# A change to a kernel

A Trainium2 kernel in raw Bass. Each change is traced through the code before it is run; then its result is given, and at the end why.

## The inputs

From the reference program:

~~~python
D_MODEL = 1024
BATCH = 1
SEQ = 512
DEPTH = 1
CTX_LEN = 256
GRID_W = 64
EPS = 1e-6
N_ATTN_HEADS = 8
ATTN_DH = 64
ATTN_DV = 2 * ATTN_DH
ATTN_QK_DIM = N_ATTN_HEADS * 2 * ATTN_DH
ATTN_V_DIM = N_ATTN_HEADS * ATTN_DV
ATTN_SCALE = ATTN_DH ** -0.5
ATTN_QBLOCK = 128
ROPE_THETA = 10000.0
ROPE_AXIS_DIM = ATTN_DH // 2
D_SSD = D_MODEL
SSD_HEADDIM = 64
SSD_HEADS = D_SSD // SSD_HEADDIM
SSD_GROUPS = 4
SSD_HPG = SSD_HEADS // SSD_GROUPS
SSD_STATE = 128
SSD_CONV_W = 3
SSD_CHUNK = 64
XBC_DIM = D_SSD + 2 * SSD_GROUPS * SSD_STATE
IN_SPLITS = (ATTN_QK_DIM, 2 * ATTN_QK_DIM, 2 * ATTN_QK_DIM + ATTN_V_DIM, 2 * ATTN_QK_DIM + ATTN_V_DIM + D_SSD, 2 * ATTN_QK_DIM + ATTN_V_DIM + D_SSD + XBC_DIM, 2 * ATTN_QK_DIM + ATTN_V_DIM + D_SSD + XBC_DIM + 2 * SSD_HEADS)
IN_COLS = IN_SPLITS[-1] + 2 * D_MODEL
N_EXPERTS = 64
EXPERT_FF = 256
SHARED_FF = 256
TOP_K = 8
N_EXPERT_GROUPS = 8
TOPK_GROUPS = 4
ROUTED_SCALE = 2.5
MOE_BLOCK = 128
DEPTH_2 = 2
N_MIXERS = 2
def setup_inputs(seed=0):
    out = dict(first_inputs(seed))
    for name, value in second_inputs(seed + 1).items():
        if name != "x":
            out[name + "_2"] = value
    return out
def setup_inputs(seed=0):
    import zlib
    import numpy as np
    out = dict(_drawn_inputs(seed))
    spreads = {}
    factors = {'lam_k2': 2.834,
     'd_skip': 2.707,
     'attn_norm_2': 2.748,
     'ffn_norm_2': 2.686,
     'a_q_norm_2': 8.0,
     'a_k_norm_2': 8.0,
     'b_gate_bias_f_2': 4.282,
     'b_gate_bias_b_2': 3.745,
     'b_out_norm_2': 6.084}
    for name, (base, spread) in spreads.items():
        noise = np.random.default_rng([zlib.crc32(name.encode()), seed]).standard_normal(out[name].shape)
        drawn = base * np.exp(spread * noise) if base else spread * noise
        out[name] = jnp.asarray(drawn.astype(out[name].dtype))
    for name, factor in factors.items():
        out[name] = (out[name] * factor).astype(out[name].dtype)
    return out
~~~

## The kernel

This version passes the check below. Parts that the changes do not touch are left out, as marked.

~~~python
from collections import Counter
from contextlib import ExitStack
import concourse.bass as bass
from concourse import mybir
from concourse.alu_op_type import AluOpType as ALU
ACT = mybir.ActivationFunctionType
AX = mybir.AxisListType
F32 = mybir.dt.float32
F32R = mybir.dt.float32r
BF16 = mybir.dt.bfloat16
I32 = mybir.dt.int32
U32 = mybir.dt.uint32
P = 128
D = 1024
KT = D // P
T = 512
TC = 256
TA = T + TC
TT = T // P
AT = TA // P
# ... lines 21 to 23 left out
E_N, E_F = 64, 256
# ... lines 25 to 53 left out
VEC = {}
def _cols():
    at = 0
    for name, n in [("cc", 16), ("b_ada", 48), ("g_pre_mix", 8), ("g_post_mix", 8), ("g_pre_ffn", 8),
# ... lines 58 to 60 left out
        VEC[name] = (at, n)
        at += n
    return at
NVEC = _cols()
CONSTS = ["ident", "ones", "pair", "triu", "tril", "triu_strict", "gtriu", "gtril"]
# ... lines 66 to 79 left out
BLOCK2_SEMS = (
    "dil_proj", "dil_proj_hi", "dil_proj_lo", "gla_proj", "gla_proj_hi", "gla_proj_lo",
    "dil_bias", "dil_cos", "dil_evac", "dil_exp", "dil_half", "dil_ln", "dil_o", "dil_out", "dil_prob",
    "dil_pv", "dil_qn", "dil_recip", "dil_rstd", "dil_scores", "dil_sin", "dil_ss", "dil_turn",
    "dil_turned", "gla_attn", "gla_b", "gla_diff", "gla_eb", "gla_ekend", "gla_enb", "gla_k", "gla_kend",
    "gla_kturn", "gla_kturned", "gla_kv", "gla_last", "gla_masked", "gla_o", "gla_omm", "gla_q", "gla_state", "gla_summed",
    "gla_zeroed", "lg_ln", "lg_out", "lg_rstd", "lg_silu", "lg_sq", "lg_sums", "lin_abs", "lin_evac",
    "lin_exp", "lin_gate", "lin_ln", "lin_raw", "lin_z", "lin_zt",
    "ff0_gated", "ff0_prod", "ff1_gated", "ff1_prod", "fn_sq", "fn_acc", "fn_hi", "fn_lo", "fn_ss", "fn_ln", "fn_rs",
    "gla_otok", "gla_oturn", "lin_ones", "lin_w", "lin_v", "lin_cols", "lin_cols_ln", "lin_cols_rs", "lg_r",
    "ff0_value", "ff0_silu", "ff0_hid_hi", "ff0_hid_lo", "ff0_down", "ff0_down_sum",
    "ff1_value", "ff1_silu", "ff1_hid_hi", "ff1_hid_lo", "ff1_down", "ff1_down_sum",
)
MOE_SEMS = tuple(name + s for name in ("moe_turn", "moe_x_free", "moe_xt_hi", "moe_xt", "moe_silu", "moe_hid",
                                       "moe_hidt", "moe_y", "moe_y_full") for s in "01") + (
    "moe_gu_hi", "moe_gu_lo", "moe_gu_used", "moe_d_used", "moe_hturn", "moe_x_col", "moe_y_col")
def two_blocks(nc, wstream, x_t, ctx_t, vecs, consts, rope_t, gmask_t, dmask_t, iota_t, w_dt, w_router,
               we_gu, we_down, w_z, w_gate_fb, h2, ys, x_saved, out_t, dbg, stop):
    ctx = ExitStack()
    with ctx:
# ... lines 100 to 102 left out
        def sem(name):
            if name in MOE_SEMS:
                name = BLOCK1_SEMS[6 + MOE_SEMS.index(name)]
            if name in BLOCK2_SEMS:
                name = BLOCK1_SEMS[BLOCK2_SEMS.index(name)]
            if name not in made:
                made[name] = ctx.enter_context(nc.semaphore(name))
            return made[name]
# ... lines 111 to 129 left out
        epst = sb("epst", [P, 1])
        ps = ctx.enter_context(nc.psum_tensor("ps", [P, 8, 512], F32))
        pf = ps[:, :, :].rearrange("p b n -> p (b n)")
        def bank(b, n=512, off=0):
            return pf[:, b * 512 + off:b * 512 + off + n]
        def view(at, *dims):
            n = 1
            for d in dims:
                n *= d
            ap = arena[:, at:at + n]
            if len(dims) == 2:
                return ap.rearrange("p (a b) -> p a b", b=dims[1])
            if len(dims) == 3:
                return ap.rearrange("p (a b c) -> p a b c", b=dims[1], c=dims[2])
            return ap
# ... lines 145 to 149 left out
        def split(ap, *dims):
            if len(dims) == 2:
                return ap.rearrange("p (a b) -> p a b", b=dims[1])
            return ap.rearrange("p (a b c) -> p a b c", b=dims[1], c=dims[2])
        def v(name, a=0, n=None):
            at, m = VEC[name]
            return vec[:, at + a:at + a + (m if n is None else n)]
        C = {name: cst[:, i, :] for i, name in enumerate(CONSTS)}
        XT = view(0, KT, T)
        HT = view(4096, KT, T)
        R = 8192
# ... lines 161 to 189 left out
        def chunk_hi(act, c):
# ... lines 191 to 193 left out
            act.activation(whalf(c, 0), ring[:, c % NSLOT, :], ACT.Copy).then_inc(sem("chunk_hi"), 1)
# ... lines 195 to 200 left out
        def product(pe, out, c, at, rhs, start, stop, n=P):
# ... lines 202 to 211 left out
        class Halved:
# ... lines 213 to 217 left out
            def high(self, act, i):
                act.activation(self.hi[i], self.src[i], ACT.Copy).then_inc(sem(self.name + "_hi"), 1)
# ... lines 220 to 225 left out
            def pair(self, i, tokens=slice(None)):
# ... lines 227 to 247 left out
        def ada_scalar(act):
            act.wait_ge(sem("loaded"), 32)
            act.activation(cs[:, :, :], split(v("cc"), KT, 2), ACT.Silu).then_inc(sem("ada_silu"), 1)
            load_exp_ln(act)
            act.wait_ge(sem("lam_dots"), 1)
            act.activation(small[:, 2:4], small[:, 0:2], ACT.Exp).then_inc(sem("lam_exp"), 1)
            for x, n, m in TOKENS:
                act.wait_ge(sem(("x_loaded", "ctx_loaded")[m]), 16)
                for k in range(KT):
                    if k >= 2:
                        act.wait_ge(sem("st_acc"), 7 * m + max(1, k - 2))
                    act.activation(SQS[m][k % 2], x[:, k, :], ACT.Square).then_inc(sem("st_sq"), 1)
            act.wait_ge(sem("chunk_done"), CH_ADA + 4)
            act.activation(ADA_OUT[:, 0:D], ADA_ROWS[:, 0:D], ACT.Copy).then_inc(sem("ada_rows"), 1)
            for x, n, m in TOKENS:
                act.wait_ge(sem("st_sums"), m + 1)
                act.activation(RSTD[m], bank(6 + m, n), ACT.Ln, scale=1.0 / D, bias=epst[:, :]).then_inc(sem("st_ln"), 1)
                act.wait_ge(sem("st_ln"), m + 1)
                act.activation(RSTD[m], RSTD[m], ACT.Exp, scale=-0.5).then_inc(sem("st_rs"), 1)
            act.wait_ge(sem("chunk_done"), CH_ADA + 8)
            act.activation(ADA_OUT[:, D:2 * D], ADA_ROWS[:, D:2 * D], ACT.Copy).then_inc(sem("ada_rows"), 1)
            chunk_hi(act, CH_QKV)
        def ada_tensor(pe):
# ... lines 271 to 277 left out
            for n in range(8):
# ... lines 279 to 286 left out
                if n == 6:
                    for x, w, m in TOKENS:
                        pe.wait_ge(sem("st_acc"), 7 * m + 7)
                        pe.matmul(bank(6 + m, w), C["ones"], SQ_TOTAL[m], start=True, stop=True).then_inc(sem("st_sums"), 1)
# ... lines 291 to 295 left out
            dve.tensor_tensor(fold[:, :], C["ident"][:, 0:E_N], C["ident"][:, E_N:P], ALU.add)
# ... lines 297 to 337 left out
        def norm(src, n, dst=None, scale=None, shift=None, residual=None, halves=None, phases4=False):
# ... lines 339 to 346 left out
            def scalar(act):
                load_exp_ln(act)
                for k in range(KT):
                    if k >= 2:
                        act.wait_ge(sem("norm_added"), 7 * m + max(1, k - 2))
                    act.activation(sq[k % 2], src[:, k, :], ACT.Square).then_inc(sem("norm_sq"), 1)
                act.wait_ge(sem("norm_summed"), m + 1)
                act.activation(rs, ss, ACT.Ln, scale=1.0 / D, bias=epst[:, :]).then_inc(sem("norm_ln"), 1)
                act.wait_ge(sem("norm_ln"), m + 1)
                act.activation(rs, rs, ACT.Exp, scale=-0.5).then_inc(sem("norm_rstd"), 1)
                if halves is not None:
                    for k in range(KT):
                        act.wait_ge(sem("norm_scaled"), 8 * m + k + 1)
                        act.activation(halves[0][k], tmp[k % 2], ACT.Copy).then_inc(sem("norm_out"), 1)
                elif dst is not None:
                    for k in range(KT):
                        act.wait_ge(sem("norm_scaled"), 8 * m + k + 1)
                        if shift is None:
                            act.activation(dst[:, k, :], tmp[k % 2], ACT.Copy).then_inc(sem("norm_out"), 1)
                        else:
                            act.activation(dst[:, k, :], tmp[k % 2], ACT.Identity, scale=scale(k),
                                           bias=shift(k)).then_inc(sem("norm_out"), 1)
# ... lines 369 to 371 left out
            def tensor(pe):
                pe.wait_ge(sem("norm_added"), 7 * m + 7)
                pe.matmul(ss, C["ones"], total, start=True, stop=True).then_inc(sem("norm_summed"), 1)
# ... lines 375 to 422 left out
        def swap_halves(sp, dst, src, done):
            for to in range(0, P, 32):
                at = to + 32 if to % 64 == 0 else to - 32
                sp.dma_start(dst[to:to + 32, :], src[at:at + 32, :]).then_inc(sem(done), 16)
# ... lines 427 to 466 left out
        def shifted_scalar(act, i):
# ... lines 468 to 470 left out
            act.activation(QX.src[i], QX.src[i], ACT.Identity, scale=a, bias=b).then_inc(sem("st_full_s"), 1)
# ... lines 472 to 477 left out
        def qkv_scalar(act):
# ... lines 479 to 486 left out
            for ch in range(12):
                a = acc(ch)
                act.wait_ge(sem("chunk_done"), CH_QKV + ch + 1)
                if ch < 8:
# ... lines 491 to 496 left out
                    act.activation(view(W0 + (ch % 2) * 1024, 1024), a[:, 0:1024], ACT.Copy).then_inc(sem("qk_raw"), 1)
                else:
                    act.activation(V[:, :, (ch - 8) * 256:(ch - 7) * 256], split(a, AT, 256),
                                   ACT.Copy).then_inc(sem("qk_raw"), 1)
# ... lines 501 to 552 left out
        def da_tensor(pe):
            def scores(n):
                h, qt = divmod(n, TT)
                for c in range(2):
                    if n >= 1:
                        pe.wait_ge(sem("da_exp"), 2 * (n - 1) + c + 1)
                    q = Q[64 * c:64 * c + 64, h, qt * P:qt * P + P]
                    pe.matmul(bank(2 * c), q, K[64 * c:64 * c + 64, h, 0:512], start=True, stop=True)
                    pe.matmul(bank(2 * c + 1, 256), q, K[64 * c:64 * c + 64, h, 512:TA], start=True,
                              stop=True).then_inc(sem("da_scores"), 1)
# ... lines 563 to 587 left out
            def square_sum(h):
                pe.wait_ge(sem("da_sq"), h + 1)
                pe.matmul(bank(7), C["ones"], view(SQ, 512), start=True, stop=True).then_inc(sem("da_ss"), 1)
# ... lines 591 to 603 left out
        def da_vector(dve):
            def row_max(n):
                s = SC[:, 16 * (n % 2):16 * (n % 2) + 16]
                for c in range(2):
                    dve.wait_ge(sem("da_scores"), 2 * n + c + 1)
                    dve.reduce_max(s[:, c:c + 1], pf[:, 1024 * c:1024 * c + TA], AX.X).then_inc(sem("da_max"), 1)
# ... lines 610 to 637 left out
        def da_scalar(act):
            def turned(n):
# ... lines 640 to 646 left out
                act.activation(wT(h)[:, :, qt * P:qt * P + P], split(bank(4, TA), AT, P),
                               ACT.Copy).then_inc(sem("da_turned"), 1)
            def head(h):
                act.wait_ge(sem("da_values"), h + 1)
                act.activation(view(SQ, 512), bank(6), ACT.Square).then_inc(sem("da_sq"), 1)
            def rstd(h):
                act.wait_ge(sem("da_ss"), h + 1)
                if h >= 1:
                    act.wait_ge(sem("da_head"), h)
                act.activation(view(SQ + 512, 512), bank(7), ACT.Ln, scale=1.0 / P,
                               bias=epst[:, :]).then_inc(sem("da_ln"), 1)
                act.wait_ge(sem("da_ln"), h + 1)
                act.activation(view(SQ + 512, 512), view(SQ + 512, 512), ACT.Exp, scale=-0.5).then_inc(sem("da_rstd"), 1)
            for n in range(NU):
                s = SC[:, 16 * (n % 2):16 * (n % 2) + 16]
                for c in range(2):
# ... lines 663 to 665 left out
                    act.activation(prob(n, c), pf[:, 1024 * c:1024 * c + TA], ACT.Exp, scale=0.125,
                                   bias=s[:, 2 + c:3 + c], accum_out=s[:, 4 + c:5 + c]).then_inc(sem("da_exp"), 1)
# ... lines 668 to 724 left out
        def part(a, j, base, n, lo, hi):
            at = base + j * n
            return a[:, at + lo:at + hi]
        def xbc_scalar(act):
# ... lines 729 to 740 left out
            for ch in range(8):
# ... lines 742 to 744 left out
                for j in range(2):
                    m = 2 * ch + j
                    for first, n, base in SEGS:
                        ins = act.activation(XBC[:, m, first:first + n], part(acc(ch), j, base, n, 0, n), ACT.Identity,
                                             scale=v("conv_w", 16 + m, 1), bias=v("conv_b", m, 1))
# ... lines 750 to 869 left out
        def ssd_tensor(pe):
# ... lines 871 to 882 left out
            def rows(m, q):
# ... lines 884 to 1126 left out
        def z_scalar(act):
            def square(g):
# ... lines 1129 to 1131 left out
                act.activation(ZQ[g % 2], Y[:, 2 * g:2 * g + 2, :], ACT.Square).then_inc(sem("z_sq"), 1)
            def rstd(g):
                load_exp_ln(act)
                act.wait_ge(sem("z_sums"), g + 1)
                if g >= 2:
                    act.wait_ge(sem("z_out"), g - 1)
                act.activation(ZR[g % 2], bank(6), ACT.Ln, scale=1.0 / 256, bias=epst[:, :]).then_inc(sem("z_ln"), 1)
                act.wait_ge(sem("z_ln"), g + 1)
                act.activation(ZR[g % 2], ZR[g % 2], ACT.Exp, scale=-0.5).then_inc(sem("z_rstd"), 1)
# ... lines 1141 to 1145 left out
            for g in range(4):
# ... lines 1147 to 1149 left out
                act.activation(ZS[g % 2], split(acc(g)[:, 0:1024], 2, T), ACT.Silu).then_inc(sem("z_silu"), 1)
# ... lines 1151 to 1214 left out
        def merge_scalar(act):
# ... lines 1216 to 1234 left out
            for n in range(4):
# ... lines 1236 to 1238 left out
                act.activation(MIX[:, 2 * n:2 * n + 2, :], split(acc(n)[:, 0:1024], 2, T),
                               ACT.Copy).then_inc(sem("mix_out"), 1)
# ... lines 1241 to 1346 left out
        def rt_tensor(pe):
            for k in range(KT):
                rows = slice(E_N * (k % 2), E_N * (k % 2) + E_N)
# ... lines 1350 to 1379 left out
            pe.matmul(bank(5, MAXBLK)[0:1], BECOL, C["ident"][:, 0:MAXBLK], start=True, stop=True).then_inc(sem("rt_turned"), 1)
# ... lines 1381 to 1388 left out
        def rt_scalar(act):
            act.wait_ge(sem("rt_halves"), 1)
            act.activation(LOGITS, bank(7), ACT.Copy).then_inc(sem("rt_folded"), 1)
            act.wait_ge(sem("rt_logits"), 1)
            act.activation(SCO.rearrange("p a b -> p (a b)"), bank(6, 256), ACT.Sigmoid).then_inc(sem("rt_scores"), 1)
            for q in range(8):
                act.wait_ge(sem("h2_turn"), q + 1)
                act.activation(H2TOK[:, q // 2, 512 * (q % 2):512 * (q % 2) + 512], bank(2 + 3 * (q % 2)),
                               ACT.Copy).then_inc(sem("h2_tok"), 1)
            act.wait_ge(sem("chunk_done"), CH_SH + 1)
            act.activation(SHID, split(acc(0)[:, 0:1024], 2, T), ACT.Silu).then_inc(sem("sh_silu"), 1)
# ... lines 1400 to 1528 left out
        def moe_tensor(pe):
# ... lines 1530 to 1585 left out
            for s in range(2):
                pe.wait_ge(sem(f"moe_x{s}"), 16)
                turn(s)
                pe.transpose(bank(6 + s, P), C["ident"], C["ident"]).then_inc(sem(f"moe_x_free{s}"), 1)
# ... lines 1590 to 1593 left out
        def moe_scalar(act):
            def high(s, j, loaded):
                act.wait_ge(sem(f"moe_w{s}{j}"), loaded)
                act.activation(expert_hi(s, j), expert_raw(s, j), ACT.Copy).then_inc(sem("moe_gu_hi"), 1)
            def turned(s, n):
                act.wait_ge(sem(f"moe_turn{s}"), n)
                act.activation(XBT[s][0], pf[:, 1024 * s:1024 * s + 1024], ACT.Copy).then_inc(sem(f"moe_xt_hi{s}"), 1)
# ... lines 1601 to 1603 left out
            def pair_of_blocks(i, back):
# ... lines 1605 to 1610 left out
                act.activation(HIDT[0], bank(6, 256), ACT.Copy).then_inc(sem("moe_hidt0"), 1)
# ... lines 1612 to 1616 left out
                act.activation(YO[0], pf[:, 0:1024], ACT.Copy).then_inc(sem("moe_y0"), 1)
                act.activation(small[:, 60:61], epst[:, :], ACT.Copy).then_inc(sem("moe_y_full0"), 1)
# ... lines 1619 to 1630 left out
        def moe_vector(dve):
# ... lines 1632 to 1642 left out
            def pair_of_blocks(i, back):
# ... lines 1644 to 1657 left out
                dve.tensor_copy(YO[1], pf[:, 1024:2048]).then_inc(sem("moe_y1"), 1)
                dve.tensor_copy(small[:, 61:62], epst[:, :]).then_inc(sem("moe_y_full1"), 1)
# ... lines 1660 to 1671 left out
        def moe_gpsimd(pool):
# ... lines 1673 to 1688 left out
            for s in range(2):
                pool.wait_ge(sem(f"moe_x_free{s}"), 1)
                pool.sem_inc(sem(f"moe_x_free{s}"), -1)
                gather_x(pool, slice(2 + s, 3 + s), s)
# ... lines 1693 to 1710 left out
        def gather_tensor(pe):
# ... lines 1712 to 1717 left out
            for t in range(TT):
                pe.wait_ge(sem("g_used"), 8 * t + 8)
                for j in range(KT):
                    mm = pe.matmul(bank(j, P, t * P), H2TOK[:, t, j * P:j * P + P], C["ident"], start=False,
                                   stop=(t == TT - 1), skip_group_check=True)
            chunk_done(mm)
        def gather_scalar(act):
            act.wait_ge(sem("chunk_done"), CH_SH + 3)
            for j in range(KT):
                act.activation(F[:, j, :], bank(j), ACT.Copy)
# ... lines 1728 to 1730 left out
        OD = view(R, KT, T)
        def dq(hq, g):
            return view(R + 4096 + 9216 * (hq % 2) + 3072 * g, 2, T)
        def dk(hq, g):
            return view(R + 5120 + 9216 * (hq % 2) + 3072 * g, 2, T)
# ... lines 1736 to 1744 stand in the diff
        def dil_load_gpsimd(pool):
            pool.dma_start(rope[:, :, :], rope_t[1]).then_inc(sem("dil_loaded"), 16)
            pool.dma_start(dmask, dmask_t).then_inc(sem("dil_loaded"), 16)
            pool.dma_start(WZ, w_z).then_inc(sem("dil_loaded"), 16)
            pool.dma_start(x_saved, XT).then_inc(sem("dil_loaded"), 16)
# ... lines 1750 to 1752 left out
        def acc2(n):
            return pf[:, (n % 2) * 1024:(n % 2) * 1024 + 1024]
        NH, NU_Q = 18, 16
        def dil_half(h):
            return h // NH, h % NH // 6, h % 6 // 2, h % 2
        def dil_norm(h):
            hq, g, s, j = dil_half(h)
            return None if s == 2 else 12 * hq + 4 * g + 2 * s + j
        def dil_share(u):
            x = u % NU_Q
            return range(NH * (u // NU_Q + 1) + x * NH // NU_Q, NH * (u // NU_Q + 1) + (x + 1) * NH // NU_Q)
# ... lines 1764 to 1772 stand in the diff
            n = dil_norm(h)
            if n is not None:
                sp.wait_ge(sem("dil_qn"), n + 1)
                swap_halves(sp, DSW, DQN, "dil_swapped")
        def dil_tensor(pe):
            def project(h, aside=None):
                hq, g, s, j = dil_half(h)
                c = CH_DIL + h // 2
                before = dil_norm(h - 1) if h else None
                def between(eighth):
                    if eighth == 1 and before is not None:
                        pair_sums(before, h - 1)
                    if eighth == 2 and aside is not None:
                        aside()
                if j == 0:
# ... lines 1788 to 1794 stand in the diff
                        mm = product(pe, out, c, k * 256 + j * P, (DH[0][k], DH[1][k]), k == 0, k == KT - 1)
                else:
                    for x in range(2 * KT):
                        t, k = 2 * j + x // KT, x % KT
                        if x % 2 == 0:
# ... lines 1800 to 1804 left out
                        pe.matmul(o, hi, wlo, start=False, stop=False)
                        mm = pe.matmul(o, lo, whi, start=False, stop=(k == KT - 1))
                if j == 0:
                    mm.then_inc(sem("dil_half"), 1)
                else:
# ... lines 1810 to 1853 stand in the diff
            values(LAST - 1)
            scores(LAST)
            for u in range(LAST, DU):
                if u + 1 < DU:
                    scores(u + 1)
                if u > LAST:
                    values(u - 1)
                turn(u)
            values(DU - 1)
        def dil_scalar(act):
            def evacuate(h):
# ... lines 1865 to 1871 stand in the diff
                    act.wait_ge(sem("chunk_done"), CH_DIL + h // 2 + 1)
# ... lines 1873 to 1905 stand in the diff
            for h in range(NH):
                evacuate(h)
            for u in range(LAST):
                if u:
# ... lines 1910 to 1913 left out
            turned(LAST - 1)
            for u in range(LAST, DU):
                exponent(u)
                if u > LAST:
                    turned(u - 1)
                if u in (LAST + 1, LAST + 3):
                    chunk_hi(act, CH_DILO + (u - LAST) // 2)
            turned(DU - 1)
        def dil_gpsimd(pool):
            chunk_lo(pool, CH_DIL)
            chunk_lo(pool, CH_DIL + 1)
            for h in range(4 * NH):
                n = dil_norm(h)
                if n is not None:
                    pool.wait_ge(sem("dil_qn"), n + 1)
                    if n >= 1:
                        pool.wait_ge(sem("dil_out"), n)
                    pool.tensor_tensor(DCO, DQN, rope[:, 0, :], ALU.mult).then_inc(sem("dil_cos"), 1)
# ... lines 1932 to 1938 left out
        def dil_vector(dve):
            def normed(h):
                hq, g, s, j = dil_half(h)
                n = dil_norm(h)
# ... lines 1943 to 1945 left out
                dve.scalar_tensor_tensor(DQN, DRAW, v(("a_q_norm", "a_k_norm")[s], g, 1), DRS,
                                         ALU.mult, ALU.mult).then_inc(sem("dil_qn"), 1)
            def rotated(h):
                hq, g, s, j = dil_half(h)
                n = dil_norm(h)
                dve.wait_ge(sem("dil_swapped"), 64 * (n + 1))
                dve.tensor_tensor(DSW, DSW, rope[:, 1, :], ALU.mult).then_inc(sem("dil_sin"), 1)
                dve.wait_ge(sem("dil_sin"), n + 1)
                dve.wait_ge(sem("dil_cos"), n + 1)
# ... lines 1955 to 1963 stand in the diff
                dve.wait_ge(sem("dil_exp"), u + 1)
                dve.reciprocal(s[:, 3:4], s[:, 2:3]).then_inc(sem("dil_recip"), 1)
                dve.wait_ge(sem("dil_recip"), u + 1)
                dve.tensor_scalar(DPB[score_pair(u)], DPB[score_pair(u)], s[:, 3:4], None, ALU.mult).then_inc(sem("dil_prob"), 1)
# ... lines 1968 to 1974 stand in the diff
                if dil_norm(h - 1) is not None:
                    normed(h - 1)
            for h in range(1, NH):
                step(h)
            for u in range(LAST):
# ... lines 1980 to 1985 left out
            output(LAST // 8 - 1)
            masked_max(LAST)
            for u in range(LAST, DU):
# ... lines 1989 to 1991 left out
                if u % 8 == 0 and u > LAST:
# ... lines 1993 to 1999 left out
        RCOL = small[:, 40:44]
        class Scaled:
# ... lines 2002 to 2005 left out
            def high(self, act, k):
                self.ready(act, k)
                act.activation(self.halves[0][k], XT[:, k, :], ACT.Identity, scale=self.gain(k)).then_inc(sem("fn_hi"), 1)
            def square(self, act, k):
# ... lines 2010 to 2013 left out
                act.activation(SQB[k % 2], XT[:, k, :], ACT.Square).then_inc(sem("fn_sq"), 1)
# ... lines 2015 to 2027 left out
            def pair(self, pe, k):
                pe.wait_ge(sem("fn_lo"), 8 * self.m + k + 1)
            def sums(self, pe, at):
                pe.wait_ge(sem("fn_acc"), 7 * self.m + 7)
                pe.matmul(at, C["ones"], SQ_SUM, start=True, stop=True).then_inc(sem("fn_ss"), 1)
            def rstd(self, act, at):
                act.wait_ge(sem("fn_ss"), self.m + 1)
                act.activation(RS, at, ACT.Ln, scale=1.0 / D, bias=epst[:, :]).then_inc(sem("fn_ln"), 1)
                act.wait_ge(sem("fn_ln"), self.m + 1)
                act.activation(RS, RS, ACT.Exp, scale=-0.5).then_inc(sem("fn_rs"), 1)
            def scale_ready(self, eng):
                eng.wait_ge(sem("fn_rs"), self.m + 1)
        def project_out(name, base, at, hi_at):
# ... lines 2041 to 2055 left out
            def source_high(act, k):
                act.activation(hi[k], src[:, k, :], ACT.Copy).then_inc(sem(name + "_hi"), 1)
# ... lines 2058 to 2084 left out
        def swiglu(f, base, scaled, banks_free):
# ... lines 2086 to 2130 left out
            def scalar(act, after=None, next_chunk=None):
                load_exp_ln(act)
                scaled.rstd(act, bank(7))
                for part, (first, tiles, t0) in enumerate(parts):
                    for n in range(tiles):
# ... lines 2136 to 2140 left out
                        act.activation(FHL[0][n], FU[n % 2], ACT.Copy).then_inc(S("hid_hi"), 1)
# ... lines 2142 to 2244 left out
        def lin_scalar(act):
# ... lines 2246 to 2248 left out
            act.activation(RCOL, bank(4, 4), ACT.Ln, scale=1.0 / D, bias=epst[:, :]).then_inc(sem("lin_cols_ln"), 1)
            act.wait_ge(sem("lin_cols_ln"), 1)
            act.activation(RCOL, RCOL, ACT.Exp, scale=-0.5).then_inc(sem("lin_cols_rs"), 1)
            act.wait_ge(sem("lin_cols_rs"), 1)
            for n in range(8):
# ... lines 2254 to 2256 left out
                if n == 0:
                    for i in range(8):
                        act.wait_ge(sem("lin_gate"), i + 1)
                        act.activation(LA[:, i // TT, i % TT, :], bank(6 + i % 2), ACT.Copy).then_inc(sem("lin_raw"), 1)
                    act.wait_ge(sem("lin_abs"), 1)
                    act.activation(LTMP, LTMP, ACT.Exp).then_inc(sem("lin_exp"), 1)
                    act.wait_ge(sem("lin_exp"), 1)
                    act.activation(LTMP, LTMP, ACT.Ln, bias=1.0).then_inc(sem("lin_ln"), 1)
                if n >= 4:
                    for t in range(TT):
                        ins = act.activation(LV[:, t, (n - 4) * 256:(n - 3) * 256], acc2(n)[:, t * 256:t * 256 + 256], ACT.Copy,
                                             scale=RCOL[:, t:t + 1])
# ... lines 2269 to 2348 left out
        def gla_tensor(pe):
# ... lines 2350 to 2377 left out
            def states(h):
# ... lines 2379 to 2381 left out
                for x, (d, i) in enumerate(KVS):
                    c = ORDER[d][i]
                    rows = slice(64 * (c % 2), 64 * (c % 2) + 64)
# ... lines 2385 to 2416 left out
        def gla_vector(dve):
# ... lines 2418 to 2423 left out
            def decays(h):
                for d in range(2):
# ... lines 2426 to 2432 left out
                    dve.tensor_tensor(split(KEL[d], NC, GC), BLS[:, d, :].unsqueeze(2).to_broadcast([P, NC, GC]),
                                      split(bank(d), NC, GC), ALU.subtract).then_inc(sem("gla_diff"), 1)
# ... lines 2435 to 2439 left out
            def masks(h):
                for d in range(2):
                    dve.wait_ge(sem("gla_attn"), 2 * h + d + 1)
                    dve.copy_predicated(AM[d], gmask[:, d:d + 1, :].to_broadcast([P, TT, GC]),
                                        split(bank(2 + d, 256), TT, GC)).then_inc(sem("gla_masked"), 1)
# ... lines 2445 to 2447 left out
                for odd in range(2):
                    rows = slice(64 * odd, 64 * odd + 64)
# ... lines 2450 to 2468 left out
        def gla_scalar(act):
            def exponents(h):
                for d in range(2):
                    i = 2 * h + d
                    act.wait_ge(sem("gla_diff"), i + 1)
                    act.activation(KEL[d], KEL[d], ACT.Exp).then_inc(sem("gla_ekend"), 1)
# ... lines 2475 to 2479 left out
                    act.activation(KTL[d], bank(d), ACT.Exp, scale=-1.0).then_inc(sem("gla_enb"), 1)
                    act.activation(EBL[d], bank(d), ACT.Exp).then_inc(sem("gla_eb"), 1)
            exponents(0)
            for h in range(GH):
                for d in range(2):
# ... lines 2485 to 2488 left out
                    act.activation(KET[d].rearrange("p a b -> p (a b)"), bank(4 + d), ACT.Copy).then_inc(sem("gla_kturned"), 1)
                    if h and d == 0:
                        act.activation(OG[:, 2 * h - 2:2 * h, :], split(bank(6, 1024), 2, T), ACT.Copy).then_inc(sem("gla_o"), 1)
# ... lines 2492 to 2496 left out
                act.activation(OTOK.rearrange("p a b -> p (a b)"), bank(4, 1024), ACT.Copy).then_inc(sem("gla_otok"), 1)
            act.wait_ge(sem("gla_oturn"), GH)
            act.activation(OG[:, 2 * GH - 2:2 * GH, :], split(bank(6, 1024), 2, T), ACT.Copy).then_inc(sem("gla_o"), 1)
# ... lines 2500 to 2533 left out
        def lgate_scalar(act):
            def rstd(g):
                act.wait_ge(sem("lg_sums"), g + 1)
                act.activation(LR[g], bank(6 + g % 2), ACT.Ln, scale=1.0 / 256, bias=epst[:, :]).then_inc(sem("lg_ln"), 1)
                act.wait_ge(sem("lg_ln"), g + 1)
                act.activation(LR[g], LR[g], ACT.Exp, scale=-0.5).then_inc(sem("lg_rstd"), 1)
# ... lines 2540 to 2548 left out
            for g in range(GH):
                act.activation(LSQ[g], OG[:, 2 * g:2 * g + 2, :], ACT.Square).then_inc(sem("lg_sq"), 1)
# ... lines 2551 to 2688 left out
def _tables(np):
    i = np.arange(P)
    eye = np.eye(P)
    pair = (i[:, None] // 64 == i[None, :] // 64) * 1.0
    triu = (i[:, None] <= i[None, :]) * 1.0
    mats = [eye, np.ones((P, P)), pair, triu, triu.T, triu - eye, triu * pair / 16.0, triu.T * pair / 16.0]
    consts = np.stack(mats, axis=1).astype(np.float32)
    def cs(ang):
        ang = np.concatenate([ang, ang, ang, ang], axis=-1)
        sign = np.where(np.arange(P) % 64 < 32, -1.0, 1.0)[:, None]
        return np.stack([np.cos(ang).T, sign * np.sin(ang).T], axis=1).astype(np.float32)
    t = np.arange(T, dtype=np.float32)
    inv1 = np.float32(10000.0) ** (-np.arange(0, 32, 2, dtype=np.float32) / np.float32(32))
    ang1 = np.concatenate([np.floor(t / 64)[:, None] * inv1, (t % 64)[:, None] * inv1], axis=-1)
    inv2 = np.float32(10000.0) ** (-np.arange(32, dtype=np.float32) / np.float32(32))
    phased = np.arange(T).reshape(P, 4).T.reshape(-1)
    ang2 = t[phased][:, None] * inv2[None, :]
    s, q = i[:, None] % 64, np.arange(64)[None, :]
    gmask = np.stack([s <= q, s > q], axis=1).astype(np.uint32)
    big = np.float32(-1e30)
# ... lines 2709 to 2715 stand in the diff
    import numpy as np
    import concourse.bacc as bacc
    from concourse.bass_utils import run_bass_kernel_spmd as launch
    g = {n: np.asarray(a) for n, a in inputs.items()}
    def feat(a):
# ... lines 2721 to 2725 left out
    def ffn(gu, down):
        gu, out, t0 = chunks(gate_up(gu)), [], 0
        for n in FF_PARTS:
            b = down[t0 * P:(t0 + n) * P].reshape(n, P, 2, 4, P)
            first, last = b[:, :, 0].transpose(0, 2, 1, 3), b[:, :, 1].transpose(2, 0, 1, 3)
            b = np.concatenate([first.reshape(-1, P, P), last.reshape(-1, P, P)]).reshape(-1, 16, P, P)
            out += [gu[t0:t0 + n], b.transpose(0, 2, 1, 3).reshape(-1, P, CHW)]
            t0 += n
        return np.concatenate(out)
# ... lines 2735 to 2738 left out
    merge = np.stack([w.reshape(D, 4, 256) for w in (wg[:, :D], wa, wg[:, D:], wsd)], axis=2).reshape(D, -1)
# ... lines 2740 to 2749 left out
    wstream = np.concatenate(stream, axis=0)
# ... lines 2751 to 2766 left out
    consts, rope1, rope2, gmask, dmask = _tables(np)
# ... lines 2768 to 2794 left out
~~~

## The check

Each version is built for the chip and then run in the instruction-level simulator with its race detector on. The run must end, and the outputs must be finite and agree with the reference within bounds. A version can fail by a data race, a semaphore race, a deadlock, NaN or inf, wrong values, a read of memory that it has not written, or a refusal by the build. The simulator fills memory that was never written with NaN and refuses most reads of bytes that still belong to an earlier tile.

## Change 1, to the kernel above

~~~diff
--- before.py
+++ after.py
@@ -1736,9 +1736,9 @@
         def dv(hq, g):
             return view(R + 6144 + 9216 * (hq % 2) + 3072 * g, TT, 256)
         DH = (rounded_rows(R + 22528, KT), rounded_rows(4096, KT))
-        DRAW, DQN, DCO, DSQ, DRS = (view(R + 26624 + 512 * b, T) for b in range(5))
-        DSW = view(R + 32256, T)
-        dmask = split(view(R + 29184, 1536).bitcast(BF16), 4, TA)
+        DRAW, DQN, DCO, DSQ, DRS = (view(at, T) for at in (R + 26624, R + 27136, R + 27648, R + 28160, R + 33280))
+        DSW = view(R + 32768, T)
+        dmask = view(R + 28672, 1664).bitcast(BF16)
         DPB = [view(R + 30720, TA), view(R + 4096, TA)]
         DPT = [view(R + 31488, AT, P), view(R + 4096 + TA, AT, P)]
         WZ = wrt[:, :, :].rearrange("p a b -> p (a b)")[:, 0:KT * 48]
@@ -1764,9 +1764,19 @@
         LAST = 3 * NU_Q
         DU = 4 * NU_Q
         def dil_unit(u):
-            return u // NU_Q, (u // 4) % 4, u % 4
-        def score_bank(u):
-            return 5 * score_pair(u)
+            return u // NU_Q, 2 * (u // 8 % 2) + u % 2, u % 8 // 2
+        def local_first(u):
+            return u < LAST and u % 2 == 1
+        def score_at(u):
+            return bank(6, TA) if u >= LAST and u % 2 else pf[:, u % 2 * TA:u % 2 * TA + TA]
+        def score_main(u):
+            return score_at(u)[:, 256:TA] if local_first(u) else score_at(u)[:, 0:512]
+        def score_local(u, g):
+            at = (0 if local_first(u) else 512) + P * (g - 1)
+            return score_at(u)[:, at:at + P]
+        def dil_mask(u):
+            at = TA * dil_unit(u)[2] + (0 if local_first(u) else 256)
+            return dmask[:, at:at + TA]
         def score_pair(u):
             return 1 if u >= LAST and u % 2 else 0
         def dil_swap(sp, h):
@@ -1788,7 +1798,9 @@
                     halves_ready(pe, c)
                 if h >= 2:
                     pe.wait_ge(sem("dil_evac"), h - 1)
-                out = bank(5 + h % 2)
+                    if dil_norm(h - 2) is not None:
+                        pe.wait_ge(sem("dil_ln"), dil_norm(h - 2) + 1)
+                out = bank(6 + h % 2)
                 if s < 2:
                     for k in range(KT):
                         between(k)
@@ -1810,44 +1822,62 @@
                     chunk_done(mm)
             def pair_sums(n, h):
                 pe.wait_ge(sem("dil_evac"), h + 1)
-                if n >= 1:
-                    pe.wait_ge(sem("dil_ln"), n)
-                pe.matmul(bank(7), C["pair"], DSQ, start=True, stop=True).then_inc(sem("dil_ss"), 1)
-            def scores(u):
+                pe.matmul(bank(6 + h % 2), C["pair"], DSQ, start=True, stop=True).then_inc(sem("dil_ss"), 1)
+            def main(u):
                 hq, hl, r = dil_unit(u)
-                rows, j, b = slice(64 * (hl % 2), 64 * (hl % 2) + 64), hl // 2, score_bank(u)
+                rows, j = slice(64 * (hl % 2), 64 * (hl % 2) + 64), hl // 2
+                return pe.matmul(score_main(u), dq(hq, 0)[rows, j, r * P:r * P + P], dk(hq, 0)[rows, j, :], start=True,
+                                 stop=True)
+            def local(u):
+                hq, hl, r = dil_unit(u)
+                rows, j = slice(64 * (hl % 2), 64 * (hl % 2) + 64), hl // 2
+                for g in (1, 2):
+                    mm = pe.matmul(score_local(u, g), dq(hq, g)[rows, j, r * P:r * P + P],
+                                   dk(hq, g)[rows, j, r * P:r * P + P], start=True, stop=True)
+                return mm
+            def both_scores(u):
+                hq = dil_unit(u)[0]
                 if u % NU_Q == 0:
                     pe.wait_ge(sem("dil_out"), 12 * hq + 12)
                     pe.wait_ge(sem("dil_evac"), NH * hq + NH)
                 if u >= 1:
-                    pe.wait_ge(sem("dil_exp"), u if u <= LAST else u - 1)
-                pe.matmul(bank(b), dq(hq, 0)[rows, j, r * P:r * P + P], dk(hq, 0)[rows, j, :], start=True, stop=True)
-                for g in (1, 2):
-                    mm = pe.matmul(bank(b + 1, P, P * (g - 1)), dq(hq, g)[rows, j, r * P:r * P + P],
-                                   dk(hq, g)[rows, j, r * P:r * P + P], start=True, stop=True)
-                mm.then_inc(sem("dil_scores"), 1)
+                    pe.wait_ge(sem("dil_exp"), u)
+                main(u)
+                local(u + 1)
+                main(u + 1).then_inc(sem("dil_scores"), 1)
+                local(u).then_inc(sem("dil_scores"), 1)
+            def scores(u):
+                hq = dil_unit(u)[0]
+                if u == LAST:
+                    pe.wait_ge(sem("dil_out"), 12 * hq + 12)
+                    pe.wait_ge(sem("dil_evac"), NH * hq + NH)
+                pe.wait_ge(sem("dil_exp"), u if u <= LAST else u - 1)
+                main(u)
+                local(u).then_inc(sem("dil_scores"), 1)
             def turn(u):
                 pe.wait_ge(sem("dil_prob"), u + 1)
                 if u >= 1:
                     pe.wait_ge(sem("dil_turned"), u)
                 for t in range(AT):
-                    mm = pe.transpose(bank(2, P, t * P), DPB[score_pair(u)][:, t * P:t * P + P], C["ident"])
+                    mm = pe.transpose(bank(3, P, t * P), DPB[score_pair(u)][:, t * P:t * P + P], C["ident"])
                 mm.then_inc(sem("dil_turn"), 1)
             def values(u):
                 hq, hl, r = dil_unit(u)
                 pe.wait_ge(sem("dil_turned"), u + 1)
                 if u % 8 == 0 and u:
                     pe.wait_ge(sem("dil_o"), u // 8)
-                o = pf[64 * (hl % 2):64 * (hl % 2) + 64, 2048 + r * P:2048 + r * P + P]
+                o = pf[64 * (hl % 2):64 * (hl % 2) + 64, 2560 + r * P:2560 + r * P + P]
                 for t in range(AT):
-                    val = (dv(hq, 0)[:, t, 64 * hl:64 * hl + 64] if t < TT
-                           else dv(hq, t - TT + 1)[:, r, 64 * hl:64 * hl + 64])
+                    key = (t + TT) % AT if local_first(u) else t
+                    val = (dv(hq, 0)[:, key, 64 * hl:64 * hl + 64] if key < TT
+                           else dv(hq, key - TT + 1)[:, r, 64 * hl:64 * hl + 64])
                     mm = pe.matmul(o, val, DPT[score_pair(u)][:, t, :], start=(t == 0), stop=(t == AT - 1))
                 mm.then_inc(sem("dil_pv"), 1)
             for h in range(NH):
                 project(h)
             for u in range(LAST):
-                scores(u)
+                if u % 2 == 0:
+                    both_scores(u)
                 for i, h in enumerate(dil_share(u)):
                     project(h, (lambda: values(u - 1)) if u and i == 0 else None)
                 turn(u)
@@ -1865,7 +1895,7 @@
                 hq, g, s, j = dil_half(h)
                 before, n = dil_norm(h - 1) if h else None, dil_norm(h)
                 if before is not None:
-                    rstd(before)
+                    rstd(before, h - 1)
                 if j == 0:
                     act.wait_ge(sem("dil_half"), h // 2 + 1)
                 else:
@@ -1873,33 +1903,33 @@
                     if h // 2 + 2 < 36:
                         chunk_hi(act, CH_DIL + h // 2 + 2)
                 if n is None:
-                    act.activation(dv(hq, g)[:, 2 * j:2 * j + 2, :].rearrange("p a b -> p (a b)"), bank(5 + h % 2),
+                    act.activation(dv(hq, g)[:, 2 * j:2 * j + 2, :].rearrange("p a b -> p (a b)"), bank(6 + h % 2),
                                    ACT.Copy).then_inc(sem("dil_evac"), 1)
                 else:
                     if n >= 1:
                         act.wait_ge(sem("dil_qn"), n)
                         act.wait_ge(sem("dil_ss"), n)
-                    act.activation(DRAW, bank(5 + h % 2), ACT.Copy)
-                    act.activation(DSQ, bank(5 + h % 2), ACT.Square).then_inc(sem("dil_evac"), 1)
-            def rstd(n):
+                    act.activation(DRAW, bank(6 + h % 2), ACT.Copy)
+                    act.activation(DSQ, bank(6 + h % 2), ACT.Square).then_inc(sem("dil_evac"), 1)
+            def rstd(n, h):
                 act.wait_ge(sem("dil_ss"), n + 1)
                 if n >= 1:
                     act.wait_ge(sem("dil_qn"), n)
-                act.activation(DRS, bank(7), ACT.Ln, scale=1.0 / 64, bias=epst[:, :]).then_inc(sem("dil_ln"), 1)
+                act.activation(DRS, bank(6 + h % 2), ACT.Ln, scale=1.0 / 64, bias=epst[:, :]).then_inc(sem("dil_ln"), 1)
                 act.wait_ge(sem("dil_ln"), n + 1)
                 act.activation(DRS, DRS, ACT.Exp, scale=-0.5).then_inc(sem("dil_rstd"), 1)
             def turned(u):
                 act.wait_ge(sem("dil_turn"), u + 1)
                 if u >= 1:
                     act.wait_ge(sem("dil_pv"), u if u <= LAST else u - 1)
-                act.activation(DPT[score_pair(u)].rearrange("p a b -> p (a b)"), bank(2, TA),
+                act.activation(DPT[score_pair(u)].rearrange("p a b -> p (a b)"), bank(3, TA),
                                ACT.Copy).then_inc(sem("dil_turned"), 1)
             def exponent(u):
                 s = SC[:, 4 * (u % 2):4 * (u % 2) + 4]
                 act.wait_ge(sem("dil_bias"), u + 1)
                 if u >= 1:
                     act.wait_ge(sem("dil_turn"), u if u <= LAST else u - 1)
-                act.activation(DPB[score_pair(u)], bank(score_bank(u), TA), ACT.Exp, scale=-1.0,
+                act.activation(DPB[score_pair(u)], score_at(u), ACT.Exp, scale=-1.0,
                                bias=s[:, 1:2], accum_out=s[:, 2:3]).then_inc(sem("dil_exp"), 1)
             chunk_hi(act, CH_DIL)
             chunk_hi(act, CH_DIL + 1)
@@ -1955,9 +1985,9 @@
                 dve.tensor_tensor((dq, dk)[s](hq, g)[:, j, :], DSW, DCO, ALU.add).then_inc(sem("dil_out"), 1)
             def masked_max(u):
                 s = SC[:, 4 * (u % 2):4 * (u % 2) + 4]
-                a = bank(score_bank(u), TA)
-                dve.wait_ge(sem("dil_scores"), u + 1)
-                dve.tensor_tensor_reduce(a, a, dmask[:, u % 4, :], -0.125, 3e38, ALU.add, ALU.min,
+                a = score_at(u)
+                dve.wait_ge(sem("dil_scores"), u + 2 if u < LAST and u % 2 == 0 else u + 1)
+                dve.tensor_tensor_reduce(a, a, dil_mask(u), -0.125, 3e38, ALU.add, ALU.min,
                                          s[:, 1:2]).then_inc(sem("dil_bias"), 1)
             def probs(u):
                 s = SC[:, 4 * (u % 2):4 * (u % 2) + 4]
@@ -1968,7 +1998,7 @@
             def output(q):
                 dve.wait_ge(sem("dil_pv"), 8 * q + 8)
                 dve.tensor_copy(OD[:, q, :].rearrange("p (u r) -> p r u", r=4),
-                                split(bank(4), 4, P)).then_inc(sem("dil_o"), 1)
+                                split(bank(5), 4, P)).then_inc(sem("dil_o"), 1)
             def step(h):
                 if h >= 2 and dil_norm(h - 2) is not None:
                     rotated(h - 2)
@@ -2709,7 +2739,7 @@
     m0 = [np.where(np.abs(phased[None, :] - (4 * i + r)[:, None]) <= 64, 0, big) for r in range(4)]
     m1 = np.where(np.abs(i[None, :] - i[:, None]) <= 64, 0, big)
     m2 = np.where((i[None, :] - i[:, None]) % 4 == 0, 0, big)
-    dmask = np.concatenate([m for r in range(4) for m in (m0[r], m1, m2)], axis=1)
+    dmask = np.concatenate([m for r in range(4) for m in (m1, m2, m0[r])] + [m1, m2], axis=1)
     return consts, cs(ang1), cs(ang2), gmask, dmask
 def kernel(**inputs):
     import ml_dtypes
~~~

### Trace

1. Hunks in order.
- Buffers: DRS moves to R+33280, DSW to R+32768, and dmask becomes a flat bf16 view at R+28672, 1664 words.
- Unit order: `hl = 2*(u//8%2)+u%2`, `r = u%8//2`. New helpers are `local_first`, `score_at`, `score_main`, `score_local` and `dil_mask`.
- Project: output goes to bank 6+h%2, with an added `dil_ln` wait.
- Pair sums: go to bank 6+h%2, and their `dil_ln` wait is dropped.
- Scores: `both_scores` for pairs below LAST, `scores` for the tail. Turn uses banks 3-4, o uses bank 5, and values use a rotated key.
- ACT: `rstd(n, h)`, bank renames, and exp from `score_at`.
- DVE: `masked_max` wait and mask, output from bank 5.
- Host: dmask order and width.

2. SBUF overlap. DH starts at R+22528. DRAW, DQN, DCO and DSQ cover R+26624..28672. dmask covers 28672..30336, DPB[0] 30720..31488, DPT[0] 31488..32256, DSW 32768..33280, DRS 33280..33792. None of these intersect. The highest word was R+32768 and is now R+33792. The arena's declaration is left out, so its limit cannot be tested. The lines that order earlier phases against these bytes are left out too.

3. Mask width. r=3 without local-first reads from 3*768+256=2560 to 3328. The host rows are 4*(128+128+512)+256=3328, and 1664 words hold 3328 bf16. The DMA pairs a 2-D view with `dmask_t`; its declaration is left out. The host array is 2-D both before and after.

4. Mask content. Odd u below LAST starts at 768r and reads m1, m2, m0[r]. Its scores lie as local g=1, local g=2, main. Even u starts at 768r+256 and reads m0[r], m1, m2, matching main then local. Tail odd units have `local_first` false and use main then local. The orders agree.

5. Values. For odd u=1, t=0..5 gives key=(t+4)%6 = 4,5,0,1,2,3. Keys 4 and 5 select `dv(hq, 1)` and `dv(hq, 2)`, the rest dv(hq,0). That is the order of the probability columns. Even u keeps key=t.

6. Unit order. u=0..7 gives hl 0,1,0,1,... and r 0,0,1,1,2,2,3,3. u=8..15 gives hl 2,3. Eight units still fill one o tile of 128 partitions by 4 r blocks, and q=u//8 is still the pair index, so `output(q)` writes the right row group. o starts at word 2560, bank 5, and ends at 3072.

7. PSUM extents. Even u: words 0..768, main in bank 0, local 512..768 in bank 1. Odd u: 768..1536, local 768..1024 in bank 1, main 1024..1536 in bank 2. Turn: 1536..2304, banks 3 and 4. Tail odd: 3072..3840, main in bank 6, local in bank 7. No matmul output crosses a bank.

8. Bank 1 is shared by u and u+1. Can PE write it while DVE reads? `both_scores(0)` increments `dil_scores` at main(1) and at local(0), giving 2. `masked_max(0)` waits for u+2=2, so all PE writes are done. `masked_max(1)` waits for 2. For u=46 the counts reach 48 and the wait is 48. `scores(48)` gives 49 against a wait of 49.

9. Can ACT's exp(0), reading bank 1, meet DVE's masked_max(1)? Scores for unit 1 no longer wait for exp(0), so DVE order decides, and the loop body is left out. In the version before, PE ran turn(0), which waits `dil_prob` 1, before scores(1). A DVE order with masked_max(1) ahead of probs(0) would have hung that passing version. So probs(0) comes first, and it holds `dve.wait_ge(sem("dil_exp"), u + 1)`, by which exp(0) has completed. This also covers the middle pair 24/25.

10. Rewriting the score banks: `both_scores(2)` waits `dil_exp` 2, so both exps of the pair are over. Tail: scores(49) waits 48 and writes banks 6-7 while unit 48 uses banks 0-1. scores(50) waits 49, so exp(48) is done. scores(51) waits 50, so exp(49) is done. No overlap.

11. Row tiles. Even units contract on partitions 0..63, odd ones on 64..127, and local(u+1) and local(u) both write bank 1. The Trainium skill's PSUM page says writes from different row tiles to one bank and quadrant collide if simultaneous. Issue order is main(u) tile 0 bank 0, local(u+1) tile 64 bank 1, main(u+1) tile 64 bank 2, local(u) tile 0 bank 1. local(u) uses the rows of main(u), which streams 512 columns; local(u+1) streams 256 beside it. The TensorE page has matmuls starting and ending in program order. local(u) therefore follows both main(u)'s stream and the start of main(u+1), which needs the array rows local(u+1) used. The two bank-1 writers are held apart in time, though by no semaphore. Every one is a single start/stop matmul, so clearing bits in bank 1 loses no sum.

12. Projection banks. h=2 writes bank 6. It waits `dil_evac` 1 and, norm(0)=0, `dil_ln` 1. pair_sums(0,0) wrote bank 6 after evac 1, and `rstd(0, 0)` reads bank 6. Ln is done before h=2 writes. h=5: norm(3)=3, wait ln 4. h=6: norm(4) is None, so evac 5 alone suffices. Pair sums of h run inside project(h+1), which accumulates in the other bank, so no open group is cleared.

13. Was the dropped `dil_ln` n wait needed? It guarded the single bank 7. pair_sums(n,h) now reuses project(h)'s bank, itself behind ln of h-2. DSQ is still protected by ACT's `dil_ss` wait.

14. Could the added wait hang? project(5) needs rstd(3), the first act of evacuate(4). That waits ss 4, posted in project(4), earlier on PE, and qn 3, posted by DVE's step(3). Across unit boundaries evacuate(h-1) is in the same or the preceding share, and depends only on earlier work. No cycle.

15. Buffer reuse over hq: both_scores(16) waits `dil_out` 24 and `dil_evac` 36, covering both of its units. Buffer 0 is rewritten only by share 16 onward, after scores of unit 15 are complete. At 48, waits of 48 and 72 also free banks 6-7 before scores(49).

16. After the phase, output(7) reads bank 5, formerly bank 4. The next phase's first banks are in omitted lines, so this stays untested.

17. Weighing: no fault follows from the printed lines. The riskiest access is bank 1, shared by two units: `dil_scores` u+2 closes PE against DVE, and probs' `dil_exp` wait closes ACT against DVE. The row-tile pair in step 11 rests on array order. Remaining doubt lies in the arena size and the next phase's banks. The forecast is that the version passes.

Verdict before the run: it passes the check (chance of passing: 77 in 100).

### Result

The version failed with a data race.

~~~text
PsumBankConflict: PSUM bank conflict (core 0): PE WRITE(ps) and the earlier PE WRITE(ps) both use PSUM bank 1, partitions 0-31, and nothing orders them: the earlier instruction is PE instruction #7631 and engine PE is only synchronized with PE instructions through #7628. PSUM collision: two Tensor Engine matmuls from different row tiles (stationary operands at SBUF partitions 64 and 0, tiling mode 64x128) write the same PSUM bank quadrant (partitions 0-127 and 0-127) without ordering. The PE array runs different row tiles of one tiling mode concurrently; on trn2 this is NRT error 1004 (PSUM_COLLISION) at 4 or more fp32 columns per matmul and silently wrong sums at 1-2 columns.
Prior Instruction I-7235 :  PE Matmult out=[dt.float32@ps_set+896:[[4096, 128], [1, 128]]] in=[dt.float32@arena_set+2771968:[[43008, 64], [1, 128]], dt.float32@arena_set+2770944:[[43008, 64], [1, 128]]] start_tensor_calc=True stop_tensor_calc=True tile_size=(64, 128) tile_position=(64, 0) 
Current Instruction I-7237 :  PE Matmult out=[dt.float32@ps_set+512:[[4096, 128], [1, 128]]] in=[dt.float32@arena_set+16384:[[43008, 64], [1, 128]], dt.float32@arena_set+15360:[[43008, 64], [1, 128]]] start_tensor_calc=True stop_tensor_calc=True tile_size=(64, 128) tile_position=(0, 0) 
~~~

## Trying a fix

The message names two PE writes to PSUM bank 1. The prior one, at word 896, has its stationary operand at partition 64: it is the g=2 matmul of `local(u + 1)`, 768+128. The current one, at word 512, starts at partition 0: it is the g=1 matmul of `local(u)`. PE is synchronized only through #7628, so program order is all that separates #7631 from #7637's counterpart in the listing, `local(u)`. The change set this off in `both_scores`, where two units share bank 1; step 11 saw the pair but took array order for ordering. Different row tiles run concurrently, so PE must wait for completion of `local(u + 1)` before `local(u)`. Moving the first `dil_scores` increment from `main(u + 1)` to `local(u + 1)` supplies that count, u+1, while keeping two increments per pair. The tail `scores` keeps one row tile per bank behind `dil_exp`.

~~~diff
--- before.py
+++ after.py
@@ -1844,6 +1844,7 @@
                     pe.wait_ge(sem("dil_exp"), u)
                 main(u)
-                local(u + 1)
-                main(u + 1).then_inc(sem("dil_scores"), 1)
+                local(u + 1).then_inc(sem("dil_scores"), 1)
+                main(u + 1)
+                pe.wait_ge(sem("dil_scores"), u + 1)
                 local(u).then_inc(sem("dil_scores"), 1)
             def scores(u):
~~~

Before a pair `dil_scores` stands at u; `local(u + 1)` makes it u+1, which PE waits for before `local(u)` makes it u+2. The wait needs only work already issued, so it cannot deadlock. `masked_max` still waits for u+2, which the last matmul of the pair posts, with `main(u + 1)` ahead of it in PE order. The remaining risk is a later fault that the stop hid: the tail in banks 6 and 7, or the next phase's banks in left-out lines. Chance of passing: 80 in 100.

The patched version passed the check.

The run confirms that the wait orders the two locals in the simulator; the patched version was not run on a chip. It cures the fault. The patch gives up the overlap of `local(u)` with `local(u + 1)`: `main(u + 1)` is issued before the wait, and the shared bank stays. The cause's "#7637's counterpart" is wrong: no such number is printed, and the current instruction is I-7237.

## Why change 1 failed

The deciding rule stands in the message and in the Trainium skill's PSUM page: different row tiles may not write one bank and quadrant at the same time, and software must order them. Disjoint columns do not help.

Before the change, all matmuls of one unit used one row tile, and the next unit to write those banks first waited for a `dil_exp` count that covered the previous user.

On a chip the PSUM page measures this kind of pair as error 1004 at four or more fp32 columns; here there are 128. Whether these two, with one matmul issued between them, overlap on silicon was not run. The code leaves them unordered, so harm is possible.

The trace in hindsight. Step 11 found the exact pair and rule, then closed it wrongly: "The two bank-1 writers are held apart in time, though by no semaphore." It relied on program-order start and end, which does not order one matmul's writes before the next one's when row tiles run concurrently. The TensorE page shows such tiles starting about 4 ns apart while each streams. It also assumed without support that `main(u)` and `main(u + 1)` separate the locals by stream length. The four calls in `both_scores` had no wait between the locals; the patched version has one.

Step 8 asked only about PE against DVE, and step 17 ranked bank 1 as riskiest yet let "array order" stand as protection. Its statement that "no fault follows from the printed lines" is false: the fault follows from the printed `both_scores`, `score_local` and row slices.

To carry over. When a change lets matmuls of one tiling mode with stationary operands at different start partitions write one PSUM bank and quadrant, look for a completion wait or an explicit drain between them; disjoint columns, issue order and a matmul in between do not replace it.
